# A change to a kernel

A Trainium2 kernel in raw Bass for eight cores. Each change is traced through the code before it is run; then its result is given, and at the end why.

## The inputs

From the reference program:

~~~python
D_MODEL = 1024
BATCH = 8
SEQ = 4096
DEPTH = 1
MEM_LEN = 256
HG_HEADS = 4
HG_KEY_DIM = 128
HG_VAL_DIM = 128
HG_KW = HG_HEADS * HG_KEY_DIM
HG_VW = HG_HEADS * HG_VAL_DIM
HG_CHUNK = 64
ATT_Q_HEADS = 8
ATT_KV_HEADS = 2
ATT_GROUP = ATT_Q_HEADS // ATT_KV_HEADS
ATT_HEAD_DIM = 64
ATT_QW = ATT_Q_HEADS * ATT_HEAD_DIM
ATT_KVW = ATT_KV_HEADS * ATT_HEAD_DIM
WINDOW = 128
ATT_BLOCK = 128
ROPE_THETA = 500000.0
ROT_DIM = ATT_HEAD_DIM // 4
MEM_HEADS = 4
MEM_HEAD_DIM = D_MODEL // MEM_HEADS
D_FF = 2816
CONV_WIDTH = 3
NORM_EPS = 1e-6
IN_SPLITS = (HG_KW, HG_KW, HG_KW, HG_VW, HG_VW, ATT_QW, ATT_KVW, ATT_KVW, D_MODEL, D_MODEL)
IN_COLS = sum(IN_SPLITS)
SPLIT_IDX = [int(c) for c in np.cumsum(IN_SPLITS)[:-1]]
def setup_inputs(seed: int = 0) -> dict:
    key = jax.random.key(seed)
    ks = jax.random.split(key, 24)
    def nrm(k, shape, scale):
        return jax.random.normal(k, shape, jnp.float32) * scale
    def gain(k, shape):
        return 1.0 + 0.02 * jax.random.normal(k, shape, jnp.float32)
    L, D = DEPTH, D_MODEL
    return {
        'x': nrm(ks[0], (BATCH, SEQ, D), 1.0),
        'mem': nrm(ks[1], (BATCH, MEM_LEN, D), 1.0),
        'positions': jnp.broadcast_to(jnp.arange(SEQ, dtype=jnp.int32), (BATCH, SEQ)),
        'norm_mix': gain(ks[2], (L, D)),
        'w_in': nrm(ks[3], (L, D, IN_COLS), D ** -0.5),
        'lower_bounds': nrm(ks[4], (2, L + 1, HG_KW), 0.5),
        'hg_norm': gain(ks[5], (L, HG_VW)),
        'attn_sink': nrm(ks[6], (L, ATT_Q_HEADS), 0.5),
        'w_br_rec': nrm(ks[7], (L, HG_VW, D), HG_VW ** -0.5),
        'w_br_att': nrm(ks[8], (L, ATT_QW, D), ATT_QW ** -0.5),
        'w_mix_out': nrm(ks[9], (L, D, D), D ** -0.5),
        'norm_mem': gain(ks[10], (L, D)),
        'norm_mem_kv': gain(ks[11], (L, D)),
        'w_mem_q': nrm(ks[12], (L, D, D), D ** -0.5),
        'w_mem_kv': nrm(ks[13], (L, D, 2 * D), D ** -0.5),
        'w_mem_o': nrm(ks[14], (L, D, D), D ** -0.5),
        'norm_ffn': gain(ks[15], (L, D)),
        'w_up': nrm(ks[16], (L, D, 2 * D_FF), D ** -0.5),
        'conv_w': nrm(ks[17], (L, CONV_WIDTH, D_FF), CONV_WIDTH ** -0.5),
        'conv_b': nrm(ks[18], (L, D_FF), 0.01),
        'w_down': nrm(ks[19], (L, D_FF, D), D_FF ** -0.5),
        'final_norm': gain(ks[20], (D,)),
    }
~~~

## The kernel

This version passes the check below. Parts that the changes do not touch are left out, as marked.

~~~python
import numpy as np
import concourse.bass as bass
import concourse.mybir as mybir
from concourse.bass_utils import run_bass_kernel_spmd
F32 = mybir.dt.float32
BF16 = mybir.dt.bfloat16
I32 = mybir.dt.int32
AF = mybir.ActivationFunctionType
ALU = mybir.AluOpType
D = 1024
KC = 8
T = 512
C = 64
NCH = T // C
# ... lines 15 to 21 left out
PIECE = 2048
NA = 4
NB = 3
# ... lines 25 to 60 left out
def build_wall(inp):
# ... lines 62 to 70 left out
    add(_f_tiles(np.concatenate([ka, _partner(ka, 2)], axis=1)))
# ... lines 72 to 77 left out
    qa = w_in[:, 2560:3072]
    qa_t, qp_t = _f_tiles(pair(qa)), _f_tiles(pair(_partner(qa, 8)))
    add(np.stack([qa_t, qp_t], axis=2))
# ... lines 81 to 90 left out
    add(np.concatenate([wu, wg], axis=2))
# ... lines 92 to 137 left out
class Lane:
    def __init__(self, eng):
        self.e = eng
        self.passed = {}
    def wait_ge(self, sem, n):
        if n > self.passed.get(sem, 0):
# ... lines 144 to 159 stand in the diff
            y = [("sc", NT - 1, p) for p in range(5)]
        else:
            y = [("up", ti - 1, j) for j in range(JF)] + [("dn", ti - 1, j) for j in range(8)]
        if ti >= 2:
            order.append(("finS", ti - 2))
        if ti == NT:
# ... lines 166 to 172 stand in the diff
                  "Y", ("m", ti, 2), ("m", ti, 3), "Y", ("m", ti, 4), ("m", ti, 5), "Y", ("m", ti, 6), ("m", ti, 7), "Y",
                  ("wo", ti, 0), ("wo", ti, 1), ("nmS", ti), "Y", ("nmM", ti), "Y", "Y", ("mq", ti, 0), ("mq", ti, 1), "Y",
                  ("mh", ti, 0), ("mh", ti, 1), "Y", ("mh", ti, 2), "Y", ("mh", ti, 3), ("mh", ti, 4), "Y",
                  ("mo", ti, 0), ("mo", ti, 1), ("nfS", ti), "Y", ("nfM", ti)]
        for st in stages:
            if st == "Y":
                order += [y.pop(0)] if y else []
            elif st[0] != "finM" or ti >= 2:
                order.append(st)
        order += y
    order += [("finS", NT - 1), ("ep", 0), ("finM", NT - 1), ("epS", 0), ("epM", 0)]
    return order
def build_program(SEQ):
    nc = bass.Bass("TRN2", target_bir_lowering=False)
    NT = SEQ // T
# ... lines 188 to 208 left out
    def sb(name, shape, dt):
        return nc.alloc_sbuf_tensor("sb_" + name, shape, dt)
# ... lines 211 to 227 left out
    KmT = sb("KmT", [128, 8, MEM], BF16)
    Vm = sb("Vm", [128, 2, D], BF16)
    WR = sb("WR", [128, (NA + NB) * PIECE], BF16)
    vtok = sb("vtok", [128, 4, 512], BF16)
# ... lines 232 to 237 stand in the diff
    PT = sb("PT", [128, 6, 512], BF16)
    oatok = sb("oatok", [128, 2, 512], BF16)
    dsm = sb("dsm", [128, 2, 8], F32)
    la = sb("la", [128, 4, NCH], F32)
    lbt = sb("lbt", [128, 4, NCH], F32)
    lg = sb("lg", [128, 4, NCH], F32)
    gam = sb("gam", [128, 2, 4, NCH], F32)
# ... lines 245 to 250 left out
    PS = [nc.alloc_psum_tensor(f"ps{i}", [128, 512], F32) for i in range(8)]
    sems = {}
    def S(name):
        if name not in sems:
            sems[name] = nc.alloc_semaphore("s_" + name)
        return sems[name]
# ... lines 257 to 262 left out
    def pr(name, a, b):
        off, _ = pidx[name]
# ... lines 265 to 267 left out
    nbuf = lambda idx: nA if idx % 2 == 0 else nF
# ... lines 269 to 282 left out
    order = stage_order(NT)
    where = {st: i for i, st in enumerate(order)}
    assert len(where) == len(order)
    norm_no = {}
    for st in order:
        if st[0][-1] == "M":
            norm_no[st[0][:-1], st[1]] = len(norm_no)
    nq = lambda kind, t: norm_no[kind, t]
    def squares_home(kind, k):
        if kind in ("n1", "nk"):
            return MGb[:, 4 + k, :] if k < 4 else XF[:, 14 + k, :]
# ... lines 294 to 301 stand in the diff
        return p if u >= 8 else 3 - p
    sc_no, pt_no = {}, {}
    for a in range(NBLK):
        for kv in range(2):
            for s in range(3):
                if 0 <= a - 1 + s < NBLK:
                    sc_no[a, kv, s] = len(sc_no) + 1
                    if s != 1:
                        pt_no[a, kv, s] = len(pt_no) + 1
    blocks_of = lambda a: [s for s in range(3) if 0 <= a - 1 + s < NBLK]
    sc_end = lambda ti: sc_no[4 * ti + 3, 1, 2 if 4 * ti + 4 < NBLK else 1] if ti >= 0 else 0
    bank_of = {}
    loads = {"A": [], "B": []}
    freed = {"A": [], "B": []}
    nslots = {"A": NA, "B": NB}
    def pe_program():
        pe = Lane(nc.tensor)
        PE = nc.tensor
        at = {"pos": 0, "X": 0, "Y": 0}
        bank_free = {}
        def take(ring, key, sem, n):
            b = (4 if ring == "X" else 0) + at[ring] % 4
            at[ring] += 1
            if b in bank_free:
                pe.wait_ge(*bank_free[b])
            bank_free[b] = (sem, n)
            bank_of[key] = b
            return PS[b]
        def weights(ring, name, sem, n, pos=None):
            m = len(loads[ring])
            loads[ring].append(name)
            freed[ring].append((sem, n, at["pos"] if pos is None else pos))
            slot = m % nslots[ring]
            pe.wait_ge(S(f"r{ring}{slot}"), 16 * (m // nslots[ring] + 1))
            o = (slot if ring == "A" else NA + slot) * PIECE
            return WR[:, o:o + PIECE]
        def project(ps, w, o, rhs, N=T, nk=KC, q=None):
            for k in range(nk):
                if q is not None:
                    pe.wait_ge(S("nrm"), 8 * q + k + 1)
                mm = PE.matmul(ps[:, 0:N], w[:, o + k * 128:o + k * 128 + 128], rhs(k), start=(k == 0), stop=(k == nk - 1))
            return mm
        def norm_M(kind, t):
            q = nq(kind, t)
            N = MEM if kind == "nk" else 1 if kind == "ep" else T
            ps = take("Y" if kind in ("fin", "ep") else "X", ("ms", q), S("rs"), 2 * q + 1)
# ... lines 348 to 351 left out
        def fz(u):
            if u < 8:
                pe.wait_ge(S("w_fzb"), 16)
            else:
# ... lines 356 to 362 stand in the diff
                    o, n, q = hd % 2 * 1024, nA, None
                ps = take("X", ("fz", u, hd), S("th"), 4 * u + hd + 1)
                project(ps, w, o, lambda k: n[:, k, :], q=q).then_inc(S("fz"), 1)
        def qr(u):
            pe.wait_ge(S("w_qr"), 16)
# ... lines 368 to 374 stand in the diff
            for blk in range(4):
                ps = take("X", ("ir", u, blk), S("vt"), 4 * u + blk + 1)
                for k in range(KC):
                    mm = PE.matmul(ps[:, :], n[:, k, blk * 128:(blk + 1) * 128], WR[:, 8192 + k * 512:8704 + k * 512],
                                   start=(k == 0), stop=(k == KC - 1))
                mm.then_inc(S("ir"), 1)
        def kv(u):
            pe.wait_ge(S("w_ka"), 16)
            n = nbuf(u)
            for i in range(2):
                ps = take("X", ("r", u, i), S("rt"), 2 * u + i + 1)
                project(ps, WR[:, 12288:14336], i * 1024, lambda k: n[:, k, :]).then_inc(S("qa"), 1)
            pe.wait_ge(S("w_va"), 16)
            ps = take("X", ("va", u), S("vst"), u + 1)
            for blk in range(4):
                for k in range(KC):
                    mm = PE.matmul(ps[:, blk * 128:(blk + 1) * 128], n[:, k, blk * 128:(blk + 1) * 128], VAW[:, k * 128:(k + 1) * 128],
                                   start=(k == 0), stop=(k == KC - 1))
            mm.then_inc(S("va"), 1)
        def mk(i):
            pe.wait_ge(S("mkl"), 16 * (i + 1))
            pe.wait_ge(S("nrm"), 8 * nq("nk", 0) + 8)
# ... lines 397 to 405 left out
            mm.then_inc(S("mk"), 1)
        def kT(u):
# ... lines 408 to 410 left out
            for half in range(2):
                ps = take("X", ("kT", u, half), S("ktok"), 2 * u + half + 1)
                psb = ps[:, :].bitcast(BF16)
                for b in range(2):
                    blk = 2 * half + b
                    for hd in range(4):
                        mm = PE.transpose(psb[:, (b * 4 + hd) * 128:(b * 4 + hd + 1) * 128], kt[:, 4 + hd, blk * 128:(blk + 1) * 128], cb("ident"))
                mm.then_inc(S("kT"), 1)
        def scan_out(u, p):
            pi, qt, v = pair_of(u, p), scan_home(u), vt_home(u)
            o_done = (S("obc"), 4 * u + p + 1) if u < 8 else (S("osum"), 4 * (u - 8) + p + 1)
            pso = take("Y" if u < 8 else "X", ("o", u, p), *o_done)
            pe.wait_ge(S("atm"), 4 * u + p + 1)
            first = 8 * u + 2 * p
            for hd in range(4):
                h = slice(hd * 128, (hd + 1) * 128)
                PE.matmul(pso[:, h], v[:, pi, h], ATm[:, p % 2, h], start=True, stop=False)
                for n in (first, first + 1):
                    if n in (0, 64):
# ... lines 430 to 436 stand in the diff
            if p > 0:
                scan_out(u, p - 1)
            if p == 4:
                return
            ring = "Y" if u < 8 else "X"
            pi, kq, v = pair_of(u, p), scan_home(u), vt_home(u)
            psA = take(ring, ("A", u, p), S("atm"), 4 * u + p + 1)
# ... lines 444 to 450 left out
                pe.wait_ge(S("vt"), 4 * u + 4)
            else:
                pe.wait_ge(S("vld"), 16 * (u - 7))
# ... lines 454 to 460 stand in the diff
                mm.then_inc(S("Up"), 1)
        def q(ti, half):
            for j in (2 * half, 2 * half + 1):
                r = 8 + 4 * ti + j
                w = weights("A", f"q{j}", S("qa"), 2 * r + 2)
                for i in range(2):
                    ps = take("X", ("r", r, i), S("rt"), 2 * r + i + 1)
                    project(ps, w, i * 1024, lambda k: nA[:, k, :]).then_inc(S("qa"), 1)
        def gr(ti):
            for hd in range(4):
                if hd % 2 == 0:
                    w = weights("A", f"gr{hd // 2}", S("gr"), 4 * ti + hd + 2)
                ps = take("X", ("gr", ti, hd), S("sgr"), 4 * ti + hd + 1)
                project(ps, w, hd % 2 * 1024, lambda k: nA[:, k, :]).then_inc(S("gr"), 1)
        def att(ti, k, kvh):
            rows = slice(64 * kvh, 64 * kvh + 64)
            if 1 <= k <= 4:
                a = 4 * ti + k - 1
                po = take("X", ("po", a, kvh), S("od"), 3 * (2 * a + kvh) + 3)
                pe.wait_ge(S("vwld"), 16 * (ti + 1))
                ss = blocks_of(a)
                for s in ss:
                    pe.wait_ge(S("pexp"), sc_no[a, kvh, s])
                    if s != 1:
                        pe.wait_ge(S("pt"), pt_no[a, kvh, s])
# ... lines 486 to 506 left out
        def og1(ti):
# ... lines 508 to 512 left out
        def m(ti, j):
            e = 8 * ti + j
            if j % 2 == 0:
                mg["a"] = weights("A", f"mg{3 * (j // 2)}", S("mga"), e + 1)
            wg = mg["a"] if j % 2 == 0 else mg["b"]
            ps = take("X", ("gr_", e), S("sgg"), 2 * e + 1)
            project(ps, wg, j % 2 * 1024, lambda k: nA[:, k, :]).then_inc(S("mgr"), 1)
            if j % 2:
                mg["c"] = weights("A", f"mg{3 * (j // 2) + 2}", S("ya"), e + 1)
            ps = take("X", ("ga_", e), S("sgg"), 2 * e + 2)
            project(ps, mg["a"] if j % 2 == 0 else mg["c"], 0 if j % 2 else 1024, lambda k: nA[:, k, :]).then_inc(S("mga"), 1)
            if j % 2 == 0:
                mg["b"] = weights("A", f"mg{3 * (j // 2) + 1}", S("mgr"), e + 2, where["m", ti, j + 1])
            wb, o = (mg["c"], 1024) if j % 2 else (mg["b"], 0)
            ps = take("X", ("yr", e), S("mg"), 3 * e + 1)
            pe.wait_ge(S("og"), 4 * ti + 4)
            project(ps, wb, o, lambda k: XA[:, OG + k, :], nk=4).then_inc(S("yr"), 1)
            ps = take("X", ("ya", e), S("mg"), 3 * e + 2)
            pe.wait_ge(S("oac"), 4 * ti + 4)
            project(ps, wb, o + 512, lambda k: XA[:, OA + k, :], nk=4).then_inc(S("ya"), 1)
        def wo(ti, half):
            pe.wait_ge(S("mg"), 24 * ti + 24)
            for j in range(4 * half, 4 * half + 4):
                if j % 2 == 0:
                    w = weights("A", f"wo{j // 2}", S("wo"), 8 * ti + j + 2)
                ps = take("X", ("wo", 8 * ti + j), S("h1"), 8 * ti + j + 1)
                project(ps, w, j % 2 * 1024, lambda k: XA[:, k, :]).then_inc(S("wo"), 1)
        def mq(ti, half):
# ... lines 541 to 545 left out
        def mh(ti, h):
# ... lines 547 to 568 left out
        def mo(ti, half):
# ... lines 570 to 599 left out
        stage = {"n1M": lambda t: norm_M("n1", t), "nkM": lambda t: norm_M("nk", t), "nmM": lambda t: norm_M("nm", t),
# ... lines 601 to 607 left out
    def act_program():
        ac = Lane(nc.scalar)
        act = nc.scalar.activation
        copy = nc.scalar.copy
        eps = sm[:, 48:49]
        def norm_S(kind, t):
            q = nq(kind, t)
            N = MEM if kind == "nk" else 1 if kind == "ep" else T
# ... lines 616 to 636 left out
        def norm_M(kind, t):
            q = nq(kind, t)
            N = MEM if kind == "nk" else 1 if kind == "ep" else T
# ... lines 640 to 645 left out
        def an(idx):
# ... lines 647 to 649 left out
        def fz(u):
            ac.wait_ge(S("kt"), 4 * u)
            if u > 8:
                ac.wait_ge(S("og"), 4 * (u - 8))
                ac.wait_ge(S("msk"), 8 * nq("nf", u - 9) + 8)
            for hd in range(4):
                ac.wait_ge(S("fz"), 4 * u + hd + 1)
                act(TH[:, hd, :], PS[bank_of["fz", u, hd]][:, :], AF.Tanh, scale=0.5).then_inc(S("th"), 1)
        def qr(u):
            for hd in range(4):
                ac.wait_ge(S("qr"), 4 * u + hd + 1)
                ac.wait_ge(S("sqd"), 4 * u + hd - 1)
                act(MG[:, hd % 2, :], PS[bank_of["qr", u, hd]][:, :], AF.Tanh, scale=0.5).then_inc(S("qs"), 1)
        def e1(u):
            d = 1 if u < 8 else 0
            ac.wait_ge(S("smv"), 4)
            ac.wait_ge(S("init"), 1)
            ac.wait_ge(S("kt"), 4 * u)
            ac.wait_ge(S("zz"), u - 8)
            if u >= 10:
                ac.wait_ge(S("msk"), 8 * nq("fin", u - 10) + 8)
            for hd in range(4):
                c = d * 4 + hd
                ac.wait_ge(S("th"), 4 * u + hd + 1)
                act(LF[:, hd, 1:T + 1], TH[:, hd, :], AF.Ln, scale=sm[:, 8 + c:9 + c], bias=sm[:, 16 + c:17 + c]).then_inc(S("lf"), 1)
        def e2(u):
            sign = 1.0 if u < 8 else -1.0
            ac.wait_ge(S("hv"), hv_base(u + 1))
            act(LF[:, :, 1:T + 1], BQ[:, :, :], AF.Exp, scale=sign).then_inc(S("ex"), 1)
# ... lines 679 to 685 stand in the diff
            ac.wait_ge(S("hgo"), 4 * (u - 1))
            v = vt_home(u)
            for blk in range(4):
                ac.wait_ge(S("ir"), 4 * u + blk + 1)
                copy(v[:, blk, :], PS[bank_of["ir", u, blk]][:, :]).then_inc(S("vt"), 1)
        def kv(u):
            ac.wait_ge(S("init"), 1)
            ac.wait_ge(S("vwst"), 16 * u)
            ac.wait_ge(S("va"), u + 1)
            copy(Vw[:, 0:4, :, 0:64], PS[bank_of["va", u]][:, :].rearrange("p (b g c) -> p b g c", b=4, g=2)).then_inc(S("vst"), 1)
        def mk(i):
            ac.wait_ge(S("mk"), i + 1)
            psr = PS[bank_of["mk", i]][:, :].rearrange("p (a b) -> p a b", a=2)
            if i < 4:
                copy(KmT[:, 2 * i:2 * i + 2, :], psr).then_inc(S("mkc"), 1)
            else:
                copy(Vm[:, :, 256 * (i - 4):256 * (i - 3)], psr).then_inc(S("mkc"), 1)
        def kT(u):
            ac.wait_ge(S("Up"), 8 * u)
            ac.wait_ge(S("ogm"), 4 * (u - 8))
            for half in range(2):
                ac.wait_ge(S("kT"), 2 * u + half + 1)
                psb = PS[bank_of["kT", u, half]][:, :].bitcast(BF16)
                copy(ktok[:, 2 * half:2 * half + 2, :], psb.rearrange("p (b n) -> p b n", b=2)).then_inc(S("ktok"), 1)
        def sc(u, p):
# ... lines 711 to 724 stand in the diff
                ac.wait_ge(S(f"obst{g % 3}"), 16 * (g // 3))
                copy(cF[:, g % 3, :], PS[bank_of["o", u, p - 1]][:, :]).then_inc(S("obc"), 1)
            if p > 0 and u >= 8:
                g = 4 * (u - 8) + p - 1
                ac.wait_ge(S("osum"), g + 1)
                ac.wait_ge(S("Up"), 8 * u + 2 * p)
                act(ktok[:, p - 1, :], TH[:, p - 1, :], AF.Square).then_inc(S("ogq"), 1)
        def gr(ti):
            ac.wait_ge(S("ro"), 8 + 4 * ti + 4)
            for hd in range(4):
                ac.wait_ge(S("gr"), 4 * ti + hd + 1)
                act(MG[:, hd, :], PS[bank_of["gr", ti, hd]][:, :], AF.Tanh, scale=0.5).then_inc(S("grt"), 1)
        def att(ti, k, kvh):
            if k <= 3:
                a = 4 * ti + k
                ac.wait_ge(S("pv"), 2 * (a - 1) + kvh + 1)
                for s in blocks_of(a):
                    i = sc_no[a, kvh, s]
                    ac.wait_ge(S("sc"), i)
                    act(PT[:, kvh * 3 + s, :], PS[bank_of["sc", a, kvh, s]][:, :], AF.Exp, scale=0.125).then_inc(S("pexp"), 1)
            if kvh == 1 and k >= 2:
                a = 4 * ti + k - 2
                ac.wait_ge(S("mo"), 8 * ti)
                ac.wait_ge(S("oT"), a + 1)
                psb = PS[bank_of["oT", a]][:, :].bitcast(BF16)
                copy(XA[:, OA:OA + 4, (k - 2) * 128:(k - 1) * 128], psb[:, 0:512].rearrange("p (a b) -> p a b", a=4)).then_inc(S("oac"), 1)
        def og1(ti):
# ... lines 752 to 757 left out
        def m(ti, j):
            e = 8 * ti + j
            ac.wait_ge(S("sgr"), 4 * ti + 4)
            ac.wait_ge(S("mg"), 3 * e - 3)
            for i, name in ((0, "mgr"), (1, "mga")):
                ac.wait_ge(S(name), e + 1)
                act(MG[:, 2 * (j % 2) + i, :], PS[bank_of[("gr_", "ga_")[i], e]][:, :], AF.Tanh, scale=0.5).then_inc(S("sgg"), 1)
        def mq(ti, half):
# ... lines 766 to 769 left out
        def mh(ti, h):
# ... lines 771 to 808 left out
        stage = {"n1M": lambda t: norm_M("n1", t), "nkM": lambda t: norm_M("nk", t), "nmM": lambda t: norm_M("nm", t),
# ... lines 810 to 817 left out
    def dve_program():
        ve = Lane(nc.vector)
        V = nc.vector
        tt, ts, stt = V.tensor_tensor, V.tensor_scalar, V.scalar_tensor_tensor
        tcopy = V.tensor_copy
        def norm_M(kind, t):
            q = nq(kind, t)
            N = MEM if kind == "nk" else 1 if kind == "ep" else T
# ... lines 826 to 851 left out
        def an(idx):
# ... lines 853 to 858 left out
            for s, ph in ((0, "phase_c"), (1, "phase_s")):
                tb = rot[:, s, :]
                ve.wait_ge(S("rp"), b)
                ts(tb, pf, cs("invf"), cs(ph), ALU.mult, ALU.add).then_inc(S("rp"), 1)
                ve.wait_ge(S("rp"), b + 1)
                ts(nint, tb, float(1.0 / (2 * np.pi)), None, ALU.mult).then_inc(S("rp"), 1)
                ve.wait_ge(S("rp"), b + 2)
                tcopy(nf, nint).then_inc(S("rp"), 1)
                ve.wait_ge(S("rp"), b + 3)
                stt(tb, nf, float(-2 * np.pi), tb, ALU.mult, ALU.add).then_inc(S("rp"), 1)
# ... lines 869 to 871 left out
        def rope(r, t1, t2, dst):
            ve.wait_ge(S("ro"), r - 1)
            for i, t in ((0, t1), (1, t2)):
                ve.wait_ge(S("qa"), 2 * r + i + 1)
                tt(t, PS[bank_of["r", r, i]][:, :], rot[:, i, :], ALU.mult).then_inc(S("rt"), 1)
            ve.wait_ge(S("rt"), 2 * r + 2)
            tt(dst, t1, t2, ALU.add).then_inc(S("ro"), 1)
        def kv(u):
            ve.wait_ge(S("sin"), 2 * u + 2)
            ve.wait_ge(S("rp"), 11 * u + 11)
            ve.wait_ge(S("kwst"), 16 * u)
            rope(u, PTf[:, 0, :], PTf[:, 1, :], KTw[:, 0:T])
        def qr(u):
            ve.wait_ge(S(f"sqst{u % 2}"), 16 * (u // 2))
            ve.wait_ge(S("qt"), 4 * (u - 1))
# ... lines 887 to 893 stand in the diff
            for hd in range(4):
                ve.wait_ge(S("lf"), 4 * u + hd + 1)
                if u < 8:
                    V.tensor_tensor_scan(BQ[:, hd, :], LF[:, hd, 0:T], cs("m01"), 0.0, ALU.add, ALU.mult).then_inc(S("cs"), 1)
                else:
                    V.tensor_tensor_scan(BQ[:, hd, :], cs("m01"), LF[:, hd, 1:T + 1], 0.0, ALU.mult, ALU.add).then_inc(S("cs"), 1)
            ve.wait_ge(S("cs"), 4 * u + 4)
            ve.wait_ge(S("lg"), 3 * u)
            bq = chunks(BQ[:, :, :])
            b = hv_base(u)
            if u < 8:
                tcopy(lbt[:], bq[:, :, :, MID]).then_inc(S("hv"), 1)
                tt(la[:], bq[:, :, :, C - 1], bq[:, :, :, MID], ALU.subtract).then_inc(S("hv"), 1)
                ve.wait_ge(S("hv"), b + 2)
                tt(la[:], la[:], chunks(LF[:, :, 1:T + 1])[:, :, :, C - 1], ALU.add).then_inc(S("hv"), 1)
                ref = lbt
            else:
                tcopy(la[:], bq[:, :, :, MID]).then_inc(S("hv"), 1)
                tt(lbt[:], bq[:, :, :, C - 1], bq[:, :, :, MID], ALU.subtract).then_inc(S("hv"), 1)
                ve.wait_ge(S("hv"), b + 2)
                ref = la
            tt(bq, bq, ref[:].unsqueeze(3).to_broadcast([128, 4, NCH, C]), ALU.subtract).then_inc(S("hv"), 1)
            ve.wait_ge(S("hv"), hv_base(u + 1))
            ve.wait_ge(S("gam"), u)
            if u < 8:
                tt(lg[:, :, 0:NCH - 1], la[:, :, 0:NCH - 1], lbt[:, :, 1:NCH], ALU.add).then_inc(S("lg"), 1)
                tt(lg[:, :, NCH - 1:NCH], la[:, :, NCH - 1:NCH], carry[:, 1, :].unsqueeze(2), ALU.add).then_inc(S("lg"), 1)
                ve.wait_ge(S("lg"), 3 * u + 2)
                tcopy(carry[:, 1, :].unsqueeze(2), lbt[:, :, 0:1]).then_inc(S("lg"), 1)
            else:
                tt(lg[:, :, 1:NCH], la[:, :, 1:NCH], lbt[:, :, 0:NCH - 1], ALU.add).then_inc(S("lg"), 1)
                tt(lg[:, :, 0:1], la[:, :, 0:1], carry[:, 0, :].unsqueeze(2), ALU.add).then_inc(S("lg"), 1)
                ve.wait_ge(S("lg"), 3 * u + 2)
                tcopy(carry[:, 0, :].unsqueeze(2), lbt[:, :, NCH - 1:NCH]).then_inc(S("lg"), 1)
        def e3(u):
# ... lines 929 to 933 left out
            for hd in range(4):
                stt(home[:, 4 + hd, :], TH[:, hd, :], -1.0, LF[:, hd, 1:T + 1], ALU.add, ALU.mult).then_inc(S("kt"), 1)
# ... lines 936 to 940 left out
            for hd in range(4):
                c = d * 4 + hd
                stt(home[:, hd, :], home[:, sq_row(u) + hd, :], sm[:, 40 + c:41 + c], BQ[:, hd, :], ALU.mult, ALU.mult).then_inc(S("qt"), 1)
        def sc(u, p):
            if p > 0 and u >= 8:
# ... lines 946 to 949 left out
                tt(TH[:, p - 1, :], PS[bank_of["o", u, p - 1]][:, :], BQ[:, p - 1, :], ALU.add).then_inc(S("osum"), 1)
# ... lines 951 to 956 left out
            tt(ATm[:, p % 2, :].rearrange("p (h t) -> p h t", h=4), PS[bank_of["A", u, p]][:, :].rearrange("p (h t) -> p h t", h=4),
               mask.unsqueeze(1).to_broadcast([128, 4, 128]), ALU.mult).then_inc(S("atm"), 1)
            ve.wait_ge(S("gam"), u + 1)
            for ci in (2 * p, 2 * p + 1):
# ... lines 961 to 976 stand in the diff
            else:
                ve.wait_ge(S("sqd"), 32)
                ve.wait_ge(S("msk"), 8 * nq("n1", NT - 1) + 8)
# ... lines 980 to 982 left out
            for j in (2 * half, 2 * half + 1):
                r = 8 + 4 * ti + j
                rope(r, MG[:, 2 * (r % 2), :], MG[:, 2 * (r % 2) + 1, :], XA[:, QR + j, :])
        def gr(ti):
            ve.wait_ge(S("sc"), sc_end(ti))
            for hd in range(4):
                ve.wait_ge(S("grt"), 4 * ti + hd + 1)
                stt(XA[:, QR + hd, :], MG[:, hd, :], 1.0, PS[bank_of["gr", ti, hd]][:, :], ALU.add, ALU.mult).then_inc(S("sgr"), 1)
        def att(ti, k, kvh):
            if 1 <= k <= 4:
# ... lines 993 to 996 left out
                ve.wait_ge(S("pv"), 2 * a + kvh + 1)
                ve.wait_ge(S("lb"), 2)
                pv = PS[bank_of["po", a, kvh]][:, 0:260].rearrange("p (h c) -> p h c", c=65)
                tt(dsm[:, 0, hs].unsqueeze(2), pv[:, :, 64:65], sm[:, 24 + 4 * kvh:28 + 4 * kvh].unsqueeze(2), ALU.add).then_inc(S("od"), 1)
                ve.wait_ge(S("od"), b + 1)
                V.reciprocal(dsm[:, 1, hs], dsm[:, 0, hs]).then_inc(S("od"), 1)
# ... lines 1003 to 1014 left out
        def og1(ti):
# ... lines 1016 to 1018 left out
        def og2(ti):
# ... lines 1020 to 1025 left out
        def m(ti, j):
            e = 8 * ti + j
            ve.wait_ge(S("hgo"), 4 * (8 + ti) + 4)
            for i, (n, y) in enumerate((("yr", "yr"), ("ya", "ya"))):
                t = MG[:, 2 * (j % 2) + i, :]
                ve.wait_ge(S("sgg"), 2 * e + i + 1)
                ve.wait_ge(S(n), e + 1)
                stt(t, t, 1.0, PS[bank_of[y, e]][:, :], ALU.add, ALU.mult).then_inc(S("mg"), 1)
            ve.wait_ge(S("mg"), 3 * e + 2)
            tt(XA[:, j, :], MG[:, 2 * (j % 2), :], MG[:, 2 * (j % 2) + 1, :], ALU.add).then_inc(S("mg"), 1)
        def wo(ti, half):
            h = hp(ti)
            if ti == 0:
                ve.wait_ge(S("xl1"), 64)
            else:
                ve.wait_ge(S(f"xp{(ti + 1) % 2}"), 16 * ((ti + 1) // 2))
            for j in range(4 * half, 4 * half + 4):
                ve.wait_ge(S("wo"), 8 * ti + j + 1)
                stt(h[:, j, H0:H0 + T], PS[bank_of["wo", 8 * ti + j]][:, :], 0.5, h[:, j, H0:H0 + T], ALU.mult, ALU.add).then_inc(S("h1"), 1)
        def mh(ti, h):
# ... lines 1046 to 1058 left out
        def mo(ti, half):
# ... lines 1060 to 1108 left out
        def ep(_):
            edges(NT)
            ve.wait_ge(S("bnd"), 4 * NT + 4)
            tt(bt[:, 0, :], bnd[:, 0, :], cwh[:, 66:88], ALU.add).then_inc(S("actl"), 1)
            tcopy(bnd[:, 1, :], ucar[:, (NT - 1) % 2, :]).then_inc(S("actl"), 1)
            ve.wait_ge(S("actt"), 1)
            ve.wait_ge(S("actl"), 2)
            stt(bnd[:, 0, :], bt[:, 1, :], 1.0, bt[:, 0, :], ALU.add, ALU.mult).then_inc(S("actl"), 1)
            ve.wait_ge(S("actl"), 3)
            tt(actl[:], bnd[:, 0, :], bnd[:, 1, :], ALU.mult).then_inc(S("actl"), 1)
            h = hp(NT - 1)
            for j in range(8):
                ve.wait_ge(S("dn"), 8 * NT + j + 1)
                w = h[:, j, H0 + T - 1:H0 + T]
                tt(w, w, PS[bank_of["dn", 8 * NT + j]][:, 0:1], ALU.add).then_inc(S("h3"), 1)
        ve.wait_ge(S("par"), 16)
        lbr = pr("lb_raw", 0, 16).rearrange("p (d s h) -> p d s h", d=2, s=2)
        tt(sm[:, 32:40].rearrange("p (d h) -> p d h", d=2), lbr[:, :, 0, :], lbr[:, :, 1, :], ALU.subtract).then_inc(S("smv"), 1)
        ve.wait_ge(S("lb"), 1)
        ts(sm[:, 8:16], sm[:, 0:8], -0.25, 0.25, ALU.mult, ALU.add).then_inc(S("smv"), 1)
        ts(sm[:, 16:24], sm[:, 0:8], 0.25, 0.75, ALU.mult, ALU.add).then_inc(S("smv"), 1)
        ve.wait_ge(S("smv"), 3)
        ts(sm[:, 40:48], sm[:, 8:16], float(-0.5 * 128 ** -0.5), None, ALU.mult).then_inc(S("smv"), 1)
        ts(sm[:, 49:53], pr("hgn", 0, 4), 0.5, None, ALU.mult)
        ts(cwh[:], pr("conv", 0, 88), 0.5, None, ALU.mult).then_inc(S("cwh"), 1)
        ve.wait_ge(S("smv"), 4)
        ve.wait_ge(S("cwh"), 1)
        ve.wait_ge(S("con"), 16)
# ... lines 1137 to 1143 stand in the diff
                stage[st[0]](*st[1:])
    def pool_program():
        po = Lane(nc.gpsimd)
        G = nc.gpsimd
        dma = G.dma_start
        casts = [[(a, min(a + CAST, g1)) for a in range(g0, g1, CAST)] for g0, g1 in zip([wcast0] + wbounds, wbounds)]
# ... lines 1150 to 1168 stand in the diff
                sq_load(0)
                kv_load(0)
                x_load(1)
        def n_load(ti):
            po.wait_ge(S("nst0"), 64)
            po.wait_ge(S("nst1"), 64)
            po.wait_ge(S("va"), 8)
            po.wait_ge(S("mq"), 8 * ti)
            dma(out=nA[:], in_=nts_d[ti]).then_inc(S("nld"), 16)
        def v_load(ti):
            po.wait_ge(S("vst0"), 64)
            po.wait_ge(S("vst1"), 64)
            po.wait_ge(S("hgo"), 28 if ti == 0 else 4 * (8 + ti))
            dma(out=vtok[:], in_=vs_d[ti]).then_inc(S("vld"), 16)
        def sq_load(ti):
            po.wait_ge(S("sqst0"), 64)
            po.wait_ge(S("sqst1"), 64)
            po.wait_ge(S("mss"), 8 * ti)
            dma(out=XA[:, 0:4, :], in_=sqs_d[ti]).then_inc(S("sqld"), 16)
        def kv_load(ti):
            po.wait_ge(S("kwst"), 16 * NT)
            po.wait_ge(S("vwst"), 16 * NT)
            po.wait_ge(S("sc"), sc_end(ti - 1))
            po.wait_ge(S("pv"), 8 * ti)
# ... lines 1193 to 1196 left out
        def x_load(ti):
            if ti == 1:
                po.wait_ge(S("nrm"), 8 * nq("n1", NT - 2) + 8)
            else:
                po.wait_ge(S(f"st{(ti + 1) % 2}"), 16 * (ti // 2))
                po.wait_ge(S("hcar"), ti - 1)
            dma(out=hp(ti)[:, :, H0:H0 + T], in_=x_d[:, :, ti * T:(ti + 1) * T]).then_inc(S(f"xp{(ti + 1) % 2}"), 16)
        def halo(ti):
            if ti + 1 < NT:
                po.wait_ge(S("h2"), 8 * ti + 8)
                if ti > 0:
                    po.wait_ge(S(f"st{ti % 2}"), 16 * ((ti - 1) // 2 + 1))
                G.tensor_copy(hp(ti + 1)[:, :, H0 - 1:H0], hp(ti)[:, :, H0 + T - 1:H0 + T]).then_inc(S("hcar"), 1)
        def finM(t):
            po.wait_ge(S("nrm"), 8 * nq("fin", t) + 8)
# ... lines 1212 to 1214 left out
            if t + 2 < NT:
                x_load(t + 2)
                halo(t + 1)
        def epM(_):
            po.wait_ge(S("nrm"), 8 * nq("ep", 0) + 8)
            dma(out=out_d[:, :, SEQ - 32:SEQ], in_=hp(NT - 1)[:, :, H0 + T - 32:H0 + T]).then_inc(S("stl"), 16)
            po.wait_ge(S("st0"), 16 * (NT // 2))
            po.wait_ge(S("st1"), 16 * (NT // 2))
            po.wait_ge(S("stl"), 16)
        def kT(u):
            if u >= 8:
                ti = u - 8
                for b in range(3):
                    po.wait_ge(S(f"obst{b}"), 16 * len(range(b, 4 * NT, 3)))
# ... lines 1229 to 1239 stand in the diff
            if u >= 8 and p == 4 and u + 1 < 2 * NT:
                v_load(u - 7)
# ... lines 1242 to 1247 stand in the diff
        def nfM(ti):
            if ti == 0:
                halo(0)
        dma(out=conb[:], in_=con_d[:, NCON:NCON + NCONB]).then_inc(S("conb"), 16)
        G.memset(sm[:, 48:49], EPS)
        G.memset(hT[1][:, :, H0 - 1:H0], 0.0)
        G.memset(gcar[:], 0.0)
        G.memset(ucar[:], 0.0)
# ... lines 1256 to 1268 stand in the diff
    def sp_program():
        sp = Lane(nc.sync)
        dma = nc.sync.dma_start
        at_stage = {}
        first = {"A": [("fz", 32, ("fz", 7)), ("fz", 32, ("fz", 7)), ("qr", 32, ("qr", 7)), ("qr", 32, ("qr", 7))],
                 "B": [("ir", 32, ("ir", 7)), ("ir", 32, ("ir", 7)), ("qa", 16, ("kv", 7))]}
        for ring in ("A", "B"):
            for m, name in enumerate(loads[ring]):
                if m < nslots[ring]:
                    s, n, st = first[ring][m]
                    free = (S(s), n, where[st])
                else:
                    free = freed[ring][m - nslots[ring]]
                at_stage.setdefault(free[2], []).append((ring, m, name, free))
        def ring_loads(pos):
            for ring, m, name, free in at_stage.get(pos, []):
                g = wgroup[name]
                n = -(-(wbounds[g] - (wbounds[g - 1] if g else wcast0)) // CAST)
                sp.wait_ge(S(f"wall{g}"), 16 * n)
                sp.wait_ge(free[0], free[1])
                slot = m % nslots[ring]
                o = (slot if ring == "A" else NA + slot) * PIECE
                dma(out=WR[:, o:o + PIECE], in_=wscr_d[:, widx[name]:widx[name] + PIECE]).then_inc(S(f"r{ring}{slot}"), 16)
        def x_load(idx):
            t0 = (NT - 1 - idx) * T
            dma(out=hT[idx % 2][:, :, H0:H0 + T], in_=x_d[:, :, t0:t0 + T]).then_inc(S(f"xl{idx % 2}"), 16)
        def pos_load(idx):
            t0 = (NT - 1 - idx) * T
            dma(out=posi, in_=pos_d[:, t0:t0 + T].partition_broadcast(128)).then_inc(S("pos"), 16)
        def n1M(idx):
            sp.wait_ge(S("nrm"), 8 * nq("n1", idx) + 8)
            dma(out=nts_d[NT - 1 - idx], in_=nbuf(idx)[:]).then_inc(S(f"nst{idx % 2}"), 16)
            if idx + 2 < NT:
                x_load(idx + 2)
        def an(idx):
            sp.wait_ge(S("sin"), 2 * idx + 2)
            dma(out=rot_d[NT - 1 - idx], in_=rot[:]).then_inc(S("rost"), 16)
            if idx + 1 < NT:
                sp.wait_ge(S("rp"), 11 * idx + 1)
                pos_load(idx + 1)
        def qr(u):
            sp.wait_ge(S("sqd"), 4 * u + 4)
            dma(out=sqs_d[NT - 1 - u], in_=scan_home(u)[:, 8:12, :]).then_inc(S(f"sqst{u % 2}"), 16)
        def ir(u):
            sp.wait_ge(S("vt"), 4 * u + 4)
            dma(out=vs_d[NT - 1 - u], in_=vt_home(u)).then_inc(S(f"vst{u % 2}"), 16)
        def kv(u):
            t0 = (NT - 1 - u) * T
            sp.wait_ge(S("ro"), u + 1)
            dma(out=k_d[:, t0:t0 + T], in_=KTw[:, 0:T]).then_inc(S("kwst"), 16)
            b0 = (NT - 1 - u) * 4
            sp.wait_ge(S("vst"), u + 1)
            dma(out=v_d[:, b0 * 2 * VW:(b0 + 4) * 2 * VW], in_=Vw[:, 0:4]).then_inc(S("vwst"), 16)
        def sc(u, p):
            if u < 8 and p > 0:
# ... lines 1324 to 1334 stand in the diff
            if st[0] in stage:
                stage[st[0]](*st[1:])
            ring_loads(pos)
# ... lines 1338 to 1350 left out
def kernel(**inputs):
    inp = {k: np.asarray(v) for k, v in inputs.items()}
    x = inp["x"].astype(np.float32, copy=False)
    B, SEQ, _ = x.shape
# ... lines 1355 to 1369 left out
~~~

## The check

Each version is built for the chip and then run in the instruction-level simulator with its race detector on. The run must end, and the outputs must be finite and agree with the reference within bounds. A version can fail by a data race, a semaphore race, a deadlock, NaN or inf, wrong values, a read of memory that it has not written, or a refusal by the build. The simulator fills memory that was never written with NaN and refuses most reads of bytes that still belong to an earlier tile. The race detector takes semaphore waits and drains, with what follows from them, as order. Queue order serves between TensorE's matmuls and transposes, except in the row-tile case below; on another engine it does not order a compute instruction's write after an earlier compute instruction's read, whatever the distance. It also counts as data races, when nothing orders them, two engines on one PSUM bank and 32-partition quadrant, reads included; two matmuls from different row tiles of one tiling mode into one bank and quadrant; and two Pool instructions in which different Q7 cores both read or both write the same 16 partitions, the cores being counted from each operand's start partition. A wait on an engine's compute instruction covers its earlier compute instructions. Most reads of SBUF or PSUM bytes last written under another tensor's name are refused, padding included.

## Change 1, to the kernel above

~~~diff
--- before.py
+++ after.py
@@ -144,16 +144,21 @@
             self.e.wait_ge(sem, n)
             self.passed[sem] = n
 def stage_order(NT):
-    order = [("n1S", 0), ("n1M", 0), ("nkS", 0), ("nkM", 0), ("an", 0)]
+    order = [("n1S", 0), ("n1M", 0), ("an", 0)]
     for i in range(NT):
         y = [("sc", i - 1, p) for p in range(5)] if i else []
-        for name in ("fz", "sc", "qr", "e1", "sc", "ir", "e2", "sc", "n1S", "kv", "an", "n1M", "e3", "sc", "kT", "sc", "mk"):
+        for name in ("qr", "kT", "sc", "fz", "e1", "sc", "ir", "nk", "e1s", "kv", "sc", "e2", "n1S", "an", "sc", "e3", "n1M", "sc", "mk"):
             if name == "sc":
                 order += [y.pop(0)] if y else []
+            elif name == "kT":
+                order += [("kT", i - 1)] if i else []
+            elif name == "nk":
+                order += [("nkS", 0), ("nkM", 0)] if i == 0 else []
             elif name in ("n1S", "n1M", "an"):
                 order += [(name, i + 1)] if i + 1 < NT else []
             else:
                 order.append((name, i))
+    order.append(("kT", NT - 1))
     for ti in range(NT + 1):
         u = NT + ti
         if ti == 0:
@@ -166,7 +171,7 @@
             order += [y.pop(0), ("finM", ti - 2)] + y
             break
         at = lambda k, kv: ("at", ti, k, kv)
-        stages = [("fz", u), ("finM", ti - 2), "Y", ("q", ti, 0), "Y", ("e1", u), ("q", ti, 1), "Y", ("e2", u), at(0, 0), "Y",
+        stages = [("fz", u), ("finM", ti - 2), "Y", ("q", ti, 0), "Y", ("e1", u), ("e1s", u), ("q", ti, 1), "Y", ("e2", u), at(0, 0), "Y",
                   at(0, 1), ("e3", u), "Y", at(1, 0), at(1, 1), "Y", ("kT", u), at(2, 0), "Y", ("sc", u, 0), at(2, 1), "Y",
                   at(3, 0), ("sc", u, 1), "Y", at(3, 1), "Y", ("sc", u, 2), at(4, 0), at(4, 1), "Y", ("gr", ti), at(5, 1),
                   "Y", ("sc", u, 3), "Y", ("sc", u, 4), "Y", ("og1", ti), "Y", ("og2", ti), "Y", ("m", ti, 0), ("m", ti, 1),
@@ -232,6 +237,7 @@
     ktok = sb("ktok", [128, 4, 512], BF16)
     ATm = sb("ATm", [128, 2, 512], BF16)
     U = sb("U", [128, 4, 128], F32)
+    Vs = sb("Vs", [128, 4, 128], F32)
     S16 = sb("S16", [128, 2, 4, 128], BF16)
     KTw = sb("KTw", [128, 6 * 128], BF16)
     Vw = sb("Vw", [128, 6, 2, VW], BF16)
@@ -294,8 +300,8 @@
         return (LFb if kind in ("fin", "ep") else THb)[:, k, 0:T]
     def hv_base(u):
         return 4 * u if u < 8 else 32 + 3 * (u - 8)
-    def s16_count(n, hd):
-        return 4 * (n - 1 if n < 64 else n - 2) + hd + 1
+    def decay_no(n):
+        return n if n < 64 else n - 1
     def chunk_of(u, ci):
         return ci if u >= 8 else NCH - 1 - ci
     def pair_of(u, p):
@@ -356,7 +362,7 @@
                 pe.wait_ge(S("nld"), 16 * (u - 7))
             for hd in range(4):
                 if u < 8:
-                    w, o, n, q = WR[:, 0:4096], hd * 1024, nbuf(u), nq("n1", u)
+                    w, o, n, q = WR[:, 0:4096], hd * 1024, nbuf(u), None
                 else:
                     if hd % 2 == 0:
                         w = weights("A", f"fzf{hd // 2}", S("fz"), 4 * u + hd + 2)
@@ -368,7 +374,7 @@
             n = nbuf(u)
             for hd in range(4):
                 ps = take("X", ("qr", u, hd), S("sqd"), 4 * u + hd + 1)
-                project(ps, WR[:, 4096:8192], hd * 1024, lambda k: n[:, k, :]).then_inc(S("qr"), 1)
+                project(ps, WR[:, 4096:8192], hd * 1024, lambda k: n[:, k, :], q=nq("n1", u)).then_inc(S("qr"), 1)
         def ir(u):
             pe.wait_ge(S("w_ir"), 16)
             n = nbuf(u)
@@ -430,7 +436,7 @@
                         continue
                     c = chunk_of(u, n % 8)
                     o = hd * 128 + 64 * (c % 2)
-                    pe.wait_ge(S("s16"), s16_count(n, hd))
+                    pe.wait_ge(S("s16"), decay_no(n))
                     mm = PE.matmul(pso[:, o:o + 64], S16[:, n % 2, hd, :], qt[:, hd, c * C:(c + 1) * C], start=False, stop=n == first + 1)
             mm.then_inc(S("hgo"), 1)
         def sc(u, p):
@@ -454,7 +460,7 @@
             for ci in (2 * p, 2 * p + 1):
                 n = 8 * u + ci
                 p0 = 64 * (chunk_of(u, ci) % 2)
-                psU = take(ring, ("Up", n), S("U"), 4 * n + 4)
+                psU = take(ring, ("Up", n), S("U"), n + 1)
                 for hd in range(4):
                     mm = PE.matmul(psU[:, hd * 128:(hd + 1) * 128], ktok[p0:p0 + 64, pi, hd * 128:(hd + 1) * 128],
                                    v[p0:p0 + 64, pi, hd * 128:(hd + 1) * 128], start=True, stop=True)
@@ -679,7 +685,7 @@
             ac.wait_ge(S("ex"), 2 * u + 1)
             act(BQ[:, :, :], BQ[:, :, :], AF.Exp, scale=-sign).then_inc(S("ex"), 1)
             ac.wait_ge(S("lg"), 3 * u + 2)
-            ac.wait_ge(S("U"), 32 * (u - 1))
+            ac.wait_ge(S("V"), decay_no(8 * u - 1) if u else 0)
             act(gam[:, u % 2], lg[:, :, :], AF.Exp).then_inc(S("gam"), 1)
         def ir(u):
             ac.wait_ge(S(f"vst{u % 2}"), 16 * (u // 2))
@@ -711,14 +717,11 @@
             if p < 4:
                 for ci in (2 * p, 2 * p + 1):
                     n = 8 * u + ci
-                    c = chunk_of(u, ci)
                     if n in (0, 64):
                         continue
-                    ac.wait_ge(S("gam"), u + 1)
                     ac.wait_ge(S("hgo"), n // 2)
-                    for hd in range(4):
-                        ac.wait_ge(S("U"), 4 * (n - 1) + hd + 1)
-                        act(S16[:, n % 2, hd, :], U[:, hd, :], AF.Copy, scale=gam[:, u % 2, hd, c:c + 1]).then_inc(S("s16"), 1)
+                    ac.wait_ge(S("V"), decay_no(n))
+                    copy(S16[:, n % 2], Vs[:, :, :]).then_inc(S("s16"), 1)
             if p > 0 and u < 8:
                 g = 4 * u + p - 1
                 ac.wait_ge(S("hgo"), g + 1)
@@ -887,7 +890,7 @@
             for hd in range(4):
                 ve.wait_ge(S("qs"), 4 * u + hd + 1)
                 stt(scan_home(u)[:, 8 + hd, :], MG[:, hd % 2, :], 1.0, PS[bank_of["qr", u, hd]][:, :], ALU.add, ALU.mult).then_inc(S("sqd"), 1)
-        def e1(u):
+        def e1s(u):
             ve.wait_ge(S("qt"), 4 * u)
             ve.wait_ge(S("osum"), 4 * (u - 8))
             ve.wait_ge(S("nrm"), 8 * nq("nk", 0) + 8)
@@ -961,16 +964,18 @@
                 n = 8 * u + ci
                 c = chunk_of(u, ci)
                 psU = PS[bank_of["Up", n]]
-                ve.wait_ge(S("Up"), n + 1)
-                for hd in range(4):
-                    if n in (0, 64):
-                        ve.wait_ge(S("s16"), s16_count(n - 1, 3) if n else 0)
-                        ve.wait_ge(S("U"), 4 * (n - 1) + hd + 1)
-                        tcopy(U[:, hd, :], psU[:, hd * 128:(hd + 1) * 128]).then_inc(S("U"), 1)
-                    else:
-                        ve.wait_ge(S("s16"), s16_count(n, hd))
-                        ve.wait_ge(S("U"), 4 * (n - 1) + hd + 1)
-                        stt(U[:, hd, :], U[:, hd, :], gam[:, u % 2, hd, c:c + 1], psU[:, hd * 128:(hd + 1) * 128], ALU.mult, ALU.add).then_inc(S("U"), 1)
+                psr = psU[:, :].rearrange("p (h v) -> p h v", h=4)
+                ve.wait_ge(S("U"), n)
+                if n in (0, 64):
+                    ve.wait_ge(S("V"), decay_no(n - 1) if n else 0)
+                    ve.wait_ge(S("Up"), n + 1)
+                    tcopy(U[:, :, :], psr).then_inc(S("U"), 1)
+                else:
+                    ve.wait_ge(S("s16"), decay_no(n) - 1)
+                    tt(Vs[:, :, :], U[:, :, :], gam[:, u % 2, :, c:c + 1].to_broadcast([128, 4, 128]), ALU.mult).then_inc(S("V"), 1)
+                    ve.wait_ge(S("V"), decay_no(n))
+                    ve.wait_ge(S("Up"), n + 1)
+                    tt(U[:, :, :], Vs[:, :, :], psr, ALU.add).then_inc(S("U"), 1)
         def q(ti, half):
             if ti:
                 ve.wait_ge(S("rold"), 16 * ti)
@@ -1137,7 +1142,7 @@
         ve.wait_ge(S("init"), 1)
         stage = {"n1M": lambda t: norm_M("n1", t), "nkM": lambda t: norm_M("nk", t), "nmM": lambda t: norm_M("nm", t),
                  "nfM": lambda t: norm_M("nf", t), "finM": lambda t: norm_M("fin", t), "epM": lambda t: norm_M("ep", t),
-                 "an": an, "qr": qr, "e1": e1, "e3": e3, "kv": kv, "sc": sc, "q": q, "gr": gr, "at": att, "og1": og1, "og2": og2,
+                 "an": an, "qr": qr, "e1s": e1s, "e3": e3, "kv": kv, "sc": sc, "q": q, "gr": gr, "at": att, "og1": og1, "og2": og2,
                  "m": m, "wo": wo, "mh": mh, "mo": mo, "up": up, "dn": dn, "ep": ep}
         for st in order:
             if st[0] in stage:
@@ -1150,19 +1155,32 @@
         todo = [(g, a, b) for g, part in enumerate(casts) for a, b in part]
         def direct(name, n, dst):
             dma(out=dst, in_=wall_d[:, widx[name]:widx[name] + n]).then_inc(S(f"w_{name}"), 16)
-        def some_casts(n):
-            for _ in range(min(n, len(todo))):
+        def cast(sem, n):
+            if todo:
+                po.wait_ge(sem, n)
                 g, a, b = todo.pop(0)
                 dma(out=wscr_d[:, a:b], in_=wall_d[:, a:b]).then_inc(S(f"wall{g}"), 16)
+        def qr(i):
+            if i > 0:
+                cast(S("qr"), 4 * i + 1)
+        def ir(i):
+            cast(S("ir"), 4 * i + 1)
+        def kv(i):
+            if i % 2:
+                cast(S("qa"), 2 * i + 1)
+        def m(ti, j):
+            if ti == 0:
+                cast(S("mgr"), j + 1)
+        def wo(ti, half):
+            if ti == 0:
+                cast(S("wo"), 4 * half + 1)
         def mk_load(i):
             po.wait_ge(S("mk"), i)
             dma(out=MK, in_=wall_d[:, widx[f"mk{i}"]:widx[f"mk{i}"] + PIECE]).then_inc(S("mkl"), 16)
         def mk(i):
             if i + 1 < NT:
                 mk_load(i + 1)
-                some_casts(5)
             else:
-                some_casts(len(todo))
                 n_load(0)
                 po.wait_ge(S("hgo"), 28)
                 v_load(0)
@@ -1229,11 +1247,15 @@
                 po.wait_ge(S("qt"), 4 * u + 4)
                 dma(out=BQ[:], in_=ob_d[4 * ti:4 * ti + 4].rearrange("q p n -> p q n")).then_inc(S("obld"), 16)
         def q(ti, half):
+            if ti == 0:
+                cast(S("qa"), 16 + 4 * half + 1)
             if half == 1 and ti + 1 < NT:
                 po.wait_ge(S("rost"), 16 * NT)
                 po.wait_ge(S("ro"), 8 + 4 * ti + 4)
                 dma(out=rot[:], in_=rot_d[ti + 1]).then_inc(S("rold"), 16)
         def att(ti, k, kvh):
+            if ti == 0 and k < 4:
+                cast(S("sc"), sc_no[k, kvh, 1])
             if k == 5 and ti + 1 < NT:
                 kv_load(ti + 1)
         def sc(u, p):
@@ -1242,6 +1264,9 @@
         def mq(ti, half):
             if half == 1 and ti + 1 < NT:
                 n_load(ti + 1)
+            if ti == 0 and half == 1:
+                while todo:
+                    cast(S("mq"), 8)
         def mh(ti, h):
             if h == 4 and ti + 1 < NT:
                 sq_load(ti + 1)
@@ -1256,13 +1281,13 @@
         G.memset(carry[:], 0.0)
         G.memset(LF[:, :, 0:1], 0.0)
         G.memset(Vw[:], 1.0).then_inc(S("init"), 1)
+        direct("qr", 4096, WR[:, 4096:8192])
         direct("fzb", 4096, WR[:, 0:4096])
-        direct("qr", 4096, WR[:, 4096:8192])
         direct("ir", 4096, WR[:, 8192:12288])
         direct("ka", 2048, WR[:, 12288:14336])
         direct("va", 1024, VAW)
         mk_load(0)
-        stage = {"mk": mk, "finM": finM, "epM": epM, "kT": kT, "q": q, "at": att, "sc": sc, "mq": mq, "mh": mh, "nfM": nfM}
+        stage = {"qr": qr, "ir": ir, "kv": kv, "m": m, "wo": wo, "mk": mk, "finM": finM, "epM": epM, "kT": kT, "q": q, "at": att, "sc": sc, "mq": mq, "mh": mh, "nfM": nfM}
         for st in order:
             if st[0] in stage:
                 stage[st[0]](*st[1:])
@@ -1324,11 +1349,13 @@
                 g = 4 * u + p - 1
                 sp.wait_ge(S("obc"), g + 1)
                 dma(out=ob_d[4 * (NT - 1 - u) + pair_of(u, p - 1)], in_=cF[:, g % 3, :]).then_inc(S(f"obst{g % 3}"), 16)
+        x_load(0)
         dma(out=par[:], in_=par_d).then_inc(S("par"), 16)
         dma(out=con[:], in_=con_d[:, 0:NCON]).then_inc(S("con"), 16)
-        x_load(0)
+        pos_load(0)
+        sp.wait_ge(S("xl0"), 16)
         dma(out=BQm, in_=mem_d).then_inc(S("memld"), 16)
-        pos_load(0)
+        sp.wait_ge(S("nrm"), 8)
         x_load(1)
         stage = {"n1M": n1M, "an": an, "qr": qr, "ir": ir, "kv": kv, "sc": sc}
         for pos, st in enumerate(order):
~~~

### Trace

1. The hunks in order.
- stage_order: ("qr", i) moves first, ("kT", i-1) follows it, a new stage "e1s" appears, nk moves into trip 0, and e2 now stands between the third and fourth "sc" slots. ("kT", NT-1) is appended after the loop.
- Main-phase list: ("e1s", u) added after ("e1", u).
- New SBUF tensor Vs [128,4,128] F32, 2 KiB per partition.
- s16_count replaced by decay_no(n): n below 64, else n-1.
- PE: fz drops its nrm waits and qr gains them; scan_out waits s16 at decay_no(n); the "Up" bank release becomes U >= n+1.
- ACT e2: the wait before the gam write changes from U >= 32*(u-1) to V >= decay_no(8u-1).
- ACT sc: one copy Vs -> S16[:, n%2], waiting on V.
- DVE: e1 is renamed e1s; the state update becomes a multiply into Vs (V+1) and an add into U (U+1).
- Pool: casts are paced by PE semaphores through qr, ir, kv, m, wo, q, att, mq; the two direct loads swap.
- SP: the start order of loads changes.

2. fz without nrm. In PE order qr(i) precedes fz(i), and qr's `project(..., q=nq("n1", u))` waits `8 * q + k + 1` for k=0..7. fz reads the same nbuf(u) after that on the same engine. Covered.

3. New tensor Vs: who writes first? For n=1 the DVE runs `tt(Vs, U, gam...)` and increments V to 1. ACT's copy for n=1 waits V >= decay_no(1)=1. n=0 and n=64 are skipped on both sides. The first read therefore follows the first write. Operands are legal: U and gam in SBUF, then Vs in SBUF with one PSUM input, psr. The Trainium skill's PSUM page allows a VectorE instruction at most one PSUM tensor input, and the add has exactly one.

4. Counts. V after chunk n is n for 1..63; n=64 adds none; n=65 gives 64 = decay_no(65). U counts one per chunk, so `S("U"), n` before chunk n means chunks 0..n-1 are done. The take with `S("U"), n + 1` frees the Up bank after its add. s16 counts like V. For chunk n, `ve.wait_ge(S("s16"), decay_no(n) - 1)` holds the overwrite of Vs until ACT has copied chunk n-1. For n=65 that is 63, the copy of n=63. For n=64, `tcopy` waits V >= 63, so U's last reader is done. These numbers agree.

5. S16 reuse: the copy for n writes slot n%2, last read by the scan_out of chunk n-2. ACT waits hgo >= n//2. For n=6 that is 3, which covers pairs 0..2, chunks 0..5. Chunk 4's reader is in pair 2, so this closes.

6. The wait before gam: `ac.wait_ge(S("V"), decay_no(8 * u - 1) if u else 0)`. It sits in ACT's e2(u), after the second `ex` activation; the printed lines of e2 run straight into it. Can V reach that value while ACT stands there? Trip i=1 of stage_order has y = sc(0,0) .. sc(0,4). Expanding the names: qr(1), kT(0), sc(0,0), fz(1), e1(1), sc(0,1), ir(1), e1s(1), kv(1), sc(0,2), e2(1), n1S(2), an(2), sc(0,3), e3(1), n1M(2), sc(0,4), mk(1). ACT takes its stages in this order, so e2(1) comes after sc(0,2) and before sc(0,3).

7. Values at e2(1). The wait is V >= decay_no(7) = 7. ACT has run sc(0,0) (n=0 skipped, n=1), sc(0,1) (n=2,3) and sc(0,2) (n=4,5), so s16 reaches 5. DVE has no e2 of its own and goes on to sc(0,3), chunks 6 and 7.
- n=6: wait s16 >= 5, met; multiply, V=6; the add follows once Up >= 7.
- n=7: wait s16 >= decay_no(7)-1 = 6. The sixth s16 increment is ACT's copy of n=6, in ACT's sc(0,3).
ACT's sc(0,3) is behind e2(1) on the in-order ACT program. e2(1) needs V=7, V=7 needs s16=6, and s16=6 needs ACT past e2(1). The cycle closes.

8. Is there another increment that could break it? V is incremented only by the DVE multiply, once per chunk other than 0 and 64. s16 is incremented only by ACT's copy. Lane.wait_ge skips a wait for more than 0 only if an equal or larger one on the same semaphore was already passed. ACT's largest earlier V wait is 5, from n=5; DVE's earlier s16 waits reach 5. Neither wait is skipped. The replaced wait asked for U >= 32*(u-1), which is 0 at u=1 and in general the chunks of u-2, the last users of gam[:, u%2]. The new number is a whole unit later.

9. Could anything fail earlier? The 0th trip uses value 0 and has no sc. The e1/e1s split: ACT's Ln writes LF, DVE e1s waits `lf` and nk's nrm before using BQ, which holds mem; that order holds. DVE kv, ir and qr keep their own waits. Squares for nk sit in MGb rows 4 and up, while qr's tanh uses MG rows 0 and 1. The waits inside the left-out norm bodies are not seen.

10. Pool pacing as a second risk: SP at ("ir",7) loads the first B-ring pieces and waits their wall group. Pool then has at most 19 casts before mk(7), where the kv_load(0) it calls waits kwst, an SP store behind that load. Whether 19 casts reach those pieces depends on CAST and wbounds, which are left out. It would also be a hang, and later than step 7.

11. Start loads: SP waits xl0 and then nrm >= 8 before x_load(1). n1 of tile 0 needs x, par, con and Pool's early work, none of which stands behind that wait in the printed lines. Order is kept.

12. Weighing: step 7 is certain on every schedule, since each wait involved is met only by an instruction behind another wait of the cycle, and it arises in trip 1, before any output. Step 10 is only possible, and of the same kind. The forecast is a hang in which ACT stands in e2(1) on V >= 7 and DVE on s16 >= 6, with the other engines piling up behind.

Verdict before the run: it deadlocks (chance of passing: 3 in 100).

### Result

The version deadlocked.

~~~text
DeadlockException: Deadlock detected!
simulate(): machine quiescent with 5 timeline(s) still parked — deadlock:
  Core 0: ACT waits for DVE, DVE waits for ACT.
  Core 0: ACT is stuck at I-16705 (EventSemaphore, just before kernel.py:689): s_V (Sem201) is 6 and must be >= 7. DVE I-21117 (TensorTensor, kernel.py:975) would add 1, but comes 1 instruction after I-21116, where DVE is stuck; 119 more instructions would add to it.
  Core 0: DVE is stuck at I-21116 (EventSemaphore, just before kernel.py:975): s_s16 (Sem132) is 5 and must be >= 6. ACT I-16722 (TensorCopy, kernel.py:724) would add 1, but comes 17 instructions after I-16705, where ACT is stuck; 120 more instructions would add to it.
  Core 0: PL is stuck at I-27415 (EventSemaphore, just before kernel.py:1179): s_mk (Sem122) is 1 and must be >= 2. PE I-614 (Matmult, kernel.py:407) would add 1, but comes 49 instructions after I-565, where PE is stuck; 6 more instructions would add to it.
  Core 0: PE is stuck at I-565 (EventSemaphore, just before kernel.py:357): s_sq (Sem102) is 24 and must be >= 25. ACT I-16709 (Activation, kernel.py:642) would add 1, but comes 4 instructions after I-16705, where ACT is stuck; 247 more instructions would add to it.
  Core 0: SP is stuck at I-27700 (EventSemaphore, just before kernel.py:1330): s_sin (Sem191) is 4 and must be >= 6. ACT I-16718 (Activation, kernel.py:655) would add 1, but comes 13 instructions after I-16705, where ACT is stuck; 11 more instructions would add to it.
~~~

## Trying a fix

Step 7 already found it: ACT is parked in e2(1) with s_V at 6 where 7 is required, and DVE with s_s16 at 5 where 6 is required. The repair must hold the gam write only for unit u-2, the previous user of gam[:, u % 2]; its last chunk is 8u-9.

~~~diff
--- before.py
+++ after.py
@@ -686,5 +686,5 @@
             act(BQ[:, :, :], BQ[:, :, :], AF.Exp, scale=-sign).then_inc(S("ex"), 1)
             ac.wait_ge(S("lg"), 3 * u + 2)
-            ac.wait_ge(S("V"), decay_no(8 * u - 1) if u else 0)
+            ac.wait_ge(S("V"), decay_no(8 * u - 9) if u > 1 else 0)
             act(gam[:, u % 2], lg[:, :, :], AF.Exp).then_inc(S("gam"), 1)
         def ir(u):
~~~

At u=1 no wait remains, so ACT reaches its sc(0,3). For u=2, 9 and 10 the counts are 7, 63 and 70, the last multiplies that read the slot being rewritten, so reuse stays ordered. No space is added. The risk is what the hang hid: Pool issues 19 casts before mk(7), and the left-out CAST and wbounds decide whether SP's loads at ("ir", 7) are covered. Passing is more likely than not. Chance of passing: 72 in 100.

The patched version deadlocked.

~~~text
DeadlockException: Deadlock detected!
simulate(): machine quiescent with 5 timeline(s) still parked — deadlock:
  Core 0: SP waits for PL, PL waits for SP.
  Core 0: SP is stuck at I-27843 (EventSemaphore, just before kernel.py:1316): s_wall3 (Sem233) is 48 and must be >= 176. PL I-27483 (DMACopy, kernel.py:1162) would add 16, but comes 7 instructions after I-27476, where PL is stuck; 7 more instructions would add to it.
  Core 0: PL is stuck at I-27476 (EventSemaphore, just before kernel.py:1213): s_kwst (Sem221) is 112 and must be >= 128. SP I-27848 (DMACopy, kernel.py:1343) would add 16, but comes 5 instructions after I-27843, where SP is stuck.
[cut]
~~~

### A second try, on top of the first

The first fault is gone; the one it hid, named as possible in step 10, now shows. PL stands in kv_load(0) on s_kwst 112, required 128; SP I-27848 would add the last 16, but SP is parked on s_wall3 48, required 176. Eleven casts fill that group and three are done. Before mk(7) Pool issues 7 casts in qr, 8 in ir and 4 in kv, 19 in all; the other eight stand behind kv_load(0). `first["B"]` makes SP wait for the group at ("ir", 7), before its store in kv(7). Change 1 moved those casts behind mk(7). SP must load the B pieces later: the eighth missing cast comes at ("at", 0, 2, 1), and the B ring's first use is likely ("up", 0, 0). ("wo", 0, 1) lies between and keeps the casts paced. The message is cut.

~~~diff
--- before.py
+++ after.py
@@ -1297,5 +1297,5 @@
         at_stage = {}
         first = {"A": [("fz", 32, ("fz", 7)), ("fz", 32, ("fz", 7)), ("qr", 32, ("qr", 7)), ("qr", 32, ("qr", 7))],
-                 "B": [("ir", 32, ("ir", 7)), ("ir", 32, ("ir", 7)), ("qa", 16, ("kv", 7))]}
+                 "B": [("ir", 32, ("wo", 0, 1)), ("ir", 32, ("wo", 0, 1)), ("qa", 16, ("wo", 0, 1))]}
         for ring in ("A", "B"):
             for m, name in enumerate(loads[ring]):
~~~

SP can now store kv(7) without wall3, so Pool leaves kv_load(0) and issues two casts in q and six by ("at", 0, 2, 1), which makes eleven for the group. The slot releases ir 32 and qa 16 are still waited for. Risks are a B piece used before ("wo", 0, 1), an A piece whose group is filled only after its use, and a race from the reordered stages around left-out norm code, which the hangs may have hidden. Chance of passing: 77 in 100.

The patched version passed the check.

The run confirms that neither cycle remains under this stage order; the patched version was not run on a chip. The patch cures the fault: SP stores `kv(7)` before it waits for `wall3`, and the paced casts stay. It gives up loading three B pieces before the main phase. Its stage rests on a guess at left-out lines, the B ring's first use. Finishing that group's casts before `kv_load(0)` would be another place, at the cost of pacing.

## Why change 1 failed

The rule, from the code and the messages: each engine's program runs in order, so a wait must not need an increment that stands behind it through another engine. Before the change, the wait ahead of the gam write asked only for the chunks of unit u-2, the last users of `gam[:, u % 2]`.

The second hang breaks the same rule between two queues of DMA work: a load's wait for its weights must not stand ahead of a store for which Pool waits before it has issued the casts of those weights. Before the change, `mk` in its last trip ran `some_casts(len(todo))` ahead of `kv_load(0)`, so every weight group was on its way before Pool waited for SP.

A chip would hang too: the semaphore waits are the program's own, not the checker's.

The trace in hindsight. The forecast was right, and step 7 decided it. Step 8's recount of the replaced wait, 32*(u-1), also holds. Step 2 holds too: it speaks of the branch that changed, u < 8; for u >= 8 no qr stage exists, and `pe.wait_ge(S("nld"), 16 * (u - 7))` serves as before.

Step 9 has two slips that do not touch the forecast: DVE has no ir stage, as its `stage` dict shows, and `squares_home` puts only the first four nk squares (k < 4) in MGb, the others in XF. Its doubt about norm bodies is settled by the patched version, which passed with those lines and this stage order.

Step 10 named a second, real fault that the first one hid. What it left open for want of CAST and wbounds, the first try's run answered: 19 casts reach only three of the eleven of the group that SP needs. Step 12 called this only possible, which was as much as the printed lines allowed.

To carry over. When the count of a wait is raised, as here, or its stage is moved in an order that several in-order engines share, recheck the wait against what follows it (the new count would have hung in the old place of `e2` too, after two "sc" slots): if the count needs an increment that waits on this engine's own later stage, it hangs. The same holds when the work that feeds a wait is put off, as the casts were: recheck each wait for it that stays in its old place.
